# Contrast adjustment rebuilt around three resident 64 KiB-per-partition tiles, with the pixel sum and the final clip divided between Vector and Scalar engines and a hand-fixed issue order

A Trainium2 kernel in Tile, reviewed for correctness before it was run.

## The reference

~~~python
import numpy as np
def setup_inputs():
    batch, c, h, w = 16, 3, 512, 512
    return {
        "x": np.random.rand(batch, c, h, w).astype(np.float32),
        "factor": np.float32(1.5),
    }
def reference(x: np.ndarray, factor: np.float32) -> np.ndarray:
    mean = np.mean(x, axis=(2, 3), keepdims=True)
    return np.clip(mean + factor * (x - mean), 0, 1).astype(np.float32)
import numpy as _np_drawn
_drawn = setup_inputs
def setup_inputs():
    _np_drawn.random.seed(108544168)
    return _drawn()
~~~

## The kernel before

This version passed the check below.

~~~python
from contextlib import ExitStack
import concourse.bass as bass
import concourse.tile as tile
from concourse import bass_utils, mybir
from concourse._compat import with_exitstack
TILE_IMGS = [4] * 11 + [2, 2]
X_BUFS = 5
STORE_ENGINE = "gpsimd"
@with_exitstack
def kernel_body(
    ctx: ExitStack,
    tc: tile.TileContext,
    x: bass.AP,
    factor: float,
    out: bass.AP,
):
    nc = tc.nc
    P = 128
    B, C, H, W = x.shape
    n_img = B * C
    n_pix = H * W
    factor = float(factor)
    f32 = mybir.dt.float32
    assert sum(TILE_IMGS) == n_img
    NMAX = max(TILE_IMGS)
    x_f = x.rearrange("b c h w -> (b c h w)")
    out_f = out.rearrange("b c h w -> (b c h w)")
    wconst = (1.0 - factor) / float(n_pix)
    consts = ctx.enter_context(tc.tile_pool(name="consts", bufs=1))
    blockw = {}
    for N in sorted(set(TILE_IMGS)):
        wt = consts.tile([P, P], f32, name=f"blockw{N}")
        PPI = P // N
        if N == 1:
            nc.gpsimd.memset(wt, wconst)
        else:
            nc.gpsimd.memset(wt, 0.0)
            for b in range(N):
                nc.gpsimd.memset(wt[b * PPI : (b + 1) * PPI, b * PPI : (b + 1) * PPI], wconst)
        blockw[N] = wt
    xpool = ctx.enter_context(tc.tile_pool(name="xpool", bufs=X_BUFS))
    rpool = ctx.enter_context(tc.tile_pool(name="rpool", bufs=12))
    bpool = ctx.enter_context(tc.tile_pool(name="bpool", bufs=12))
    psum = ctx.enter_context(tc.tile_pool(name="psum", bufs=8, space=bass.MemoryType.PSUM))
    if STORE_ENGINE == "sync":
        store_eng = nc.sync
    elif STORE_ENGINE == "act":
        store_eng = nc.scalar
    else:
        store_eng = nc.gpsimd
    pix_off = 0
    for i, N in enumerate(TILE_IMGS):
        FREE = n_pix * N // P
        npix_tile = n_pix * N
        xt = xpool.tile([P, NMAX * n_pix // P], f32, name="xt")[:, :FREE]
        src = bass.AP(tensor=x_f.tensor, offset=pix_off, ap=[[FREE, P], [1, FREE]])
        dst = bass.AP(tensor=out_f.tensor, offset=pix_off, ap=[[FREE, P], [1, FREE]])
        nc.sync.dma_start(out=xt, in_=src)
        rsum = rpool.tile([P, 1], f32)
        nc.vector.tensor_reduce(
            out=rsum,
            in_=xt,
            axis=mybir.AxisListType.X,
            op=mybir.AluOpType.add,
        )
        pbias = psum.tile([P, 1], f32)
        nc.tensor.matmul(pbias, blockw[N], rsum, start=True, stop=True)
        bias = bpool.tile([P, 1], f32)
        nc.scalar.copy(out=bias, in_=pbias)
        nc.scalar.activation(
            out=xt,
            in_=xt,
            func=mybir.ActivationFunctionType.Relu,
            bias=bias,
            scale=factor,
        )
        nc.vector.tensor_scalar(
            out=xt,
            in0=xt,
            scalar1=1.0,
            scalar2=None,
            op0=mybir.AluOpType.min,
        )
        store_eng.dma_start(out=dst, in_=xt)
        pix_off += npix_tile
_INS = ['x', 'factor']
_OUTS = [((16, 3, 512, 512), 'float32')]
_NUMBERS = {'factor': 1.5}
def kernel(**inputs):
    import numpy as _np
    import concourse.bacc as _bacc
    import concourse.tile as _tile
    from concourse import mybir as _mybir
    from concourse.bass_utils import run_bass_kernel_spmd as _run
    nc = _bacc.Bacc("TRN2", target_bir_lowering=False, num_devices=1)
    arrays, args = {}, []
    for name in _INS:
        if name in _NUMBERS:
            args.append(_NUMBERS[name])
            continue
        a = _np.ascontiguousarray(inputs[name])
        if a.dtype.kind in "iu":
            a = a.astype(_np.int64)
        arrays[f"in_{name}_dram"] = a
        args.append(nc.dram_tensor(f"in_{name}_dram", a.shape, _mybir.dt.from_np(a.dtype), kind="ExternalInput").ap())
    for i, (shape, dtype) in enumerate(_OUTS):
        dt = _mybir.dt.from_np(_np.dtype(dtype))
        args.append(nc.dram_tensor(f"out_{i}_dram", shape, dt, kind="ExternalOutput").ap())
    with _tile.TileContext(nc) as tc:
        kernel_body(tc, *args)
    r = _run(nc, [arrays], core_ids=[0])
    got = tuple(r.results[0][f"out_{i}_dram"] for i in range(len(_OUTS)))
    return got[0]
~~~

## The change

The kernel handles eight images per tile, sixteen partitions each, and keeps three whole tiles in SBUF so that loads, compute and stores of neighbouring tiles overlap. Vector sums the first half of each row and Scalar sums the second half through `accum_out`. Five accumulating matmuls against a block-diagonal constant turn the partial sums into a per-partition bias of `(1 - factor) * mean`. Vector then clips `OWN` columns by itself, the remaining chunks go through a Scalar Relu and a Vector min, and interleaved row-halves are stored from the Scalar queue, with the order pinned by `tc.manual_schedule()`.

~~~diff
--- before.py
+++ after.py
@@ -1,12 +1,17 @@
 from contextlib import ExitStack
 import concourse.bass as bass
 import concourse.tile as tile
-from concourse import bass_utils, mybir
+from concourse import mybir
 from concourse._compat import with_exitstack
-TILE_IMGS = [4] * 11 + [2, 2]
-X_BUFS = 5
-STORE_ENGINE = "gpsimd"
+P = 128
+ROW = 16384
+BUFS = 3
+HALF = ROW // 2
+OWN = 3840
+CHUNKS = (4096, 4096, 2816, 1536)
+JUNK = 2048
+PARTS = 2
 @with_exitstack
 def kernel_body(
     ctx: ExitStack,
     tc: tile.TileContext,
@@ -14,76 +19,88 @@
     factor: float,
     out: bass.AP,
 ):
     nc = tc.nc
-    P = 128
+    f32 = mybir.dt.float32
+    Alu = mybir.AluOpType
+    Act = mybir.ActivationFunctionType
     B, C, H, W = x.shape
-    n_img = B * C
-    n_pix = H * W
+    n_img, n_pix = B * C, H * W
+    ppi = n_pix // ROW
+    per_tile = P // ppi
+    n_tiles = n_img // per_tile
+    assert OWN + sum(CHUNKS) == ROW
+    assert ppi * ROW == n_pix and per_tile * n_tiles == n_img
     factor = float(factor)
-    f32 = mybir.dt.float32
-    assert sum(TILE_IMGS) == n_img
-    NMAX = max(TILE_IMGS)
+    wconst = (1.0 - factor) / float(n_pix)
     x_f = x.rearrange("b c h w -> (b c h w)")
     out_f = out.rearrange("b c h w -> (b c h w)")
-    wconst = (1.0 - factor) / float(n_pix)
+    def dram(ap, t, r, parts):
+        return bass.AP(
+            tensor=ap.tensor, offset=(t * P + r) * ROW, ap=[[parts * ROW, P // parts], [1, ROW]]
+        )
     consts = ctx.enter_context(tc.tile_pool(name="consts", bufs=1))
-    blockw = {}
-    for N in sorted(set(TILE_IMGS)):
-        wt = consts.tile([P, P], f32, name=f"blockw{N}")
-        PPI = P // N
-        if N == 1:
-            nc.gpsimd.memset(wt, wconst)
-        else:
-            nc.gpsimd.memset(wt, 0.0)
-            for b in range(N):
-                nc.gpsimd.memset(wt[b * PPI : (b + 1) * PPI, b * PPI : (b + 1) * PPI], wconst)
-        blockw[N] = wt
-    xpool = ctx.enter_context(tc.tile_pool(name="xpool", bufs=X_BUFS))
-    rpool = ctx.enter_context(tc.tile_pool(name="rpool", bufs=12))
-    bpool = ctx.enter_context(tc.tile_pool(name="bpool", bufs=12))
-    psum = ctx.enter_context(tc.tile_pool(name="psum", bufs=8, space=bass.MemoryType.PSUM))
-    if STORE_ENGINE == "sync":
-        store_eng = nc.sync
-    elif STORE_ENGINE == "act":
-        store_eng = nc.scalar
-    else:
-        store_eng = nc.gpsimd
-    pix_off = 0
-    for i, N in enumerate(TILE_IMGS):
-        FREE = n_pix * N // P
-        npix_tile = n_pix * N
-        xt = xpool.tile([P, NMAX * n_pix // P], f32, name="xt")[:, :FREE]
-        src = bass.AP(tensor=x_f.tensor, offset=pix_off, ap=[[FREE, P], [1, FREE]])
-        dst = bass.AP(tensor=out_f.tensor, offset=pix_off, ap=[[FREE, P], [1, FREE]])
-        nc.sync.dma_start(out=xt, in_=src)
-        rsum = rpool.tile([P, 1], f32)
+    xpool = ctx.enter_context(tc.tile_pool(name="xpool", bufs=1))
+    jpool = ctx.enter_context(tc.tile_pool(name="jpool", bufs=1))
+    rpool = ctx.enter_context(tc.tile_pool(name="rpool", bufs=2))
+    bpool = ctx.enter_context(tc.tile_pool(name="bpool", bufs=2))
+    psum = ctx.enter_context(tc.tile_pool(name="psum", bufs=2, space=bass.MemoryType.PSUM))
+    blockw = consts.tile([P, P], f32, name="blockw")
+    nc.gpsimd.memset(blockw, 0.0)
+    for a in range(0, P, 2 * ppi):
+        mid, end = a + ppi, a + 2 * ppi
+        nc.gpsimd.memset(blockw[a:end, mid:end], wconst)
+        nc.gpsimd.memset(blockw[a:mid, mid:end], 0.0)
+        nc.gpsimd.memset(blockw[a:mid, a:mid], wconst)
+    bufs = [xpool.tile([P, ROW], f32, name=f"x{b}") for b in range(BUFS)]
+    def load(t):
+        xt = bufs[t % BUFS]
+        parts = 1 if t == 0 else PARTS
+        for r in range(parts):
+            nc.sync.dma_start(out=xt[r::parts, :], in_=dram(x_f, t, r, parts))
+    def compute(t):
+        xt = bufs[t % BUFS]
+        n_act = (ROW - HALF) // JUNK
+        sums = rpool.tile([P, 1 + n_act], f32, name="sums")
         nc.vector.tensor_reduce(
-            out=rsum,
-            in_=xt,
-            axis=mybir.AxisListType.X,
-            op=mybir.AluOpType.add,
+            out=sums[:, 0:1], in_=xt[:, 0:HALF], axis=mybir.AxisListType.X, op=Alu.add
         )
-        pbias = psum.tile([P, 1], f32)
-        nc.tensor.matmul(pbias, blockw[N], rsum, start=True, stop=True)
-        bias = bpool.tile([P, 1], f32)
+        for j in range(n_act):
+            junk = jpool.tile([P, JUNK], f32, name="junk")
+            a = HALF + j * JUNK
+            nc.scalar.activation(
+                out=junk, in_=xt[:, a : a + JUNK], func=Act.Copy, accum_out=sums[:, 1 + j : 2 + j]
+            )
+        pbias = psum.tile([P, 1], f32, name="pbias")
+        for j in range(1 + n_act):
+            nc.tensor.matmul(pbias, blockw, sums[:, j : j + 1], start=j == 0, stop=j == n_act)
+        bias = bpool.tile([P, 1], f32, name="bias")
         nc.scalar.copy(out=bias, in_=pbias)
-        nc.scalar.activation(
-            out=xt,
-            in_=xt,
-            func=mybir.ActivationFunctionType.Relu,
-            bias=bias,
-            scale=factor,
+        own = xt[:, 0:OWN]
+        nc.vector.tensor_scalar(
+            out=own, in0=own, scalar1=factor, scalar2=bias, op0=Alu.mult, op1=Alu.add
         )
         nc.vector.tensor_scalar(
-            out=xt,
-            in0=xt,
-            scalar1=1.0,
-            scalar2=None,
-            op0=mybir.AluOpType.min,
+            out=own, in0=own, scalar1=0.0, scalar2=1.0, op0=Alu.max, op1=Alu.min
         )
-        store_eng.dma_start(out=dst, in_=xt)
-        pix_off += npix_tile
+        c = OWN
+        for n in CHUNKS:
+            part = xt[:, c : c + n]
+            nc.scalar.activation(out=part, in_=part, func=Act.Relu, bias=bias, scale=factor)
+            nc.vector.tensor_scalar(out=part, in0=part, scalar1=1.0, scalar2=None, op0=Alu.min)
+            c += n
+    def store(t):
+        xt = bufs[t % BUFS]
+        for r in range(PARTS):
+            nc.scalar.dma_start(out=dram(out_f, t, r, PARTS), in_=xt[r::PARTS, :])
+    with tc.manual_schedule():
+        for t in range(min(BUFS, n_tiles)):
+            load(t)
+        for t in range(n_tiles):
+            compute(t)
+            store(t)
+            if t + BUFS < n_tiles:
+                load(t + BUFS)
 _INS = ['x', 'factor']
 _OUTS = [((16, 3, 512, 512), 'float32')]
 _NUMBERS = {'factor': 1.5}
 def kernel(**inputs):
~~~

## The check

The check is the build for the chip, then a run in the instruction-level simulator with its race detector on. The run must end, and the outputs must be finite and agree with the reference within bounds. The ways it can end:

A. it passes
B. a data race: two accesses to the same memory (SBUF, PSUM or DRAM) that nothing orders, a PSUM bank conflict among them
C. a semaphore race: a wait that different increments can meet, or an increment or clear that is not ordered with a wait and can change what the wait sees
D. deadlock or hang: instructions wait on each other for ever, whether the build finds the cycle, the simulator stops, or the run times out
E. NaN or inf turns up in an output or on the way
F. wrong values: finite, but they differ from the reference by more than the check allows
G. a read of memory that was never written or still holds another tile's data, or an access out of bounds
H. the build refuses the kernel: no space, an operand or instruction that the hardware rules do not allow, or a check of the builder such as low-precision accumulation
I. the chip stops the program with an error

## The review, before the run

**Shapes and coverage.** `ppi` = 262144/16384 = 16, `per_tile` = 8 and `n_tiles` = 6. `OWN + sum(CHUNKS)` = 3840 + 12544 = 16384, so every column is clipped once. `n_act` = 4, and the Scalar pieces start at 8192, 10240, 12288 and 14336 and end at 16384. Vector sums columns 0 to 8191, so every pixel is summed once.

**DRAM indexing.** `offset=(t * P + r) * ROW` with row step `parts * ROW` matches `xt[r::parts, :]`. The halves are the even and odd partitions, 64 each. `load(0)` uses one part. Only DMAs use the partition step of two, and they carry it in dim 0. Every compute operand steps one partition.

**Space.** Names separate slots: the old `blockw2` and `blockw4` both lived in a `bufs=1` pool, and that version passed. So `x0`, `x1` and `x2` are separate slots of 64 KiB, 192 KiB in all. Adding junk at 8 KiB, `blockw` at 0.5 KiB and some small tiles gives about 200.7 KiB per partition. The Trainium skill's page "SBUF — State Buffer" gives about 208 KiB usable. PSUM uses two banks.

**`blockw`.** In each 32-row group the first memset fills columns `mid:end` on all 32 rows. The next zeroes them on the upper 16 rows, and the third fills `a:mid` there. The result is 16-wide diagonal blocks. Every start partition is 0, 32, 64 or 96.

**x tiles.** The whole-partition reduce and activations overlap both load halves and so depend on both. In-place work on `own` and `part` follows the reads through matmul, `bias` copy and the consumer. Each store half overlaps all column ranges written by Vector. `load(t + BUFS)` comes after `store(t)` in program order and overwrites the same partitions, so the write-after-read edge exists. If interleaved halves were taken as overlapping, that would only add waits.

**Small tiles.**
- `sums` has column 0 from Vector and columns 1 to 4 from Scalar. All five are written before the five matmuls read them.
- `accum_out` must overwrite its column with this instruction's sum. Separate columns mean no running total is assumed between instructions.
- `pbias` is one accumulation group, `start=j == 0`, alone in its bank. The Trainium skill's page "PSUM — Partial Sum Buffer" requires the first matmul of a group to clear, and it does.
- `junk` has one slot, but only Scalar writes it and nothing reads it.
- `bias`, `sums` and `pbias` have two slots, and every user of trip t precedes trip t+2 in the code.

**Deadlock.** Scalar runs four sums, the copy (needs PE, which needs the Vector reduce), four Relus, then stores (need the Vector mins). Vector runs the reduce, the `own` operations (need the copy), then the mins (need the Relus). Sync loads need old stores. Every wait points backwards in one program order, so there is no cycle.

**Semaphores.** There are 11 loads and 12 stores, all on hardware queues and all synchronised by Tile. No count is written by hand.

**Numerics.** `1.5x - 0.5*mean` clipped to [0,1] equals the reference. `wconst` is -2^-19, which is exact. `own` applies max 0 then min 1; the chunks apply Relu then min 1. All data is fp32.

**Operands.** `scalar1=factor, scalar2=bias` mixes an immediate with an fp32 `[P, 1]` pointer, and only one pointer scalar is present. Copy uses default scale and bias.

**Least trust.** `with tc.manual_schedule():` must keep slot releases and dependency waits while fixing the order. The single `junk` slot is reallocated 24 times inside it. Next come the strided partition slice `xt[r::PARTS, :]`, in the builder and in the race detector, and `accum_out` on Copy. The code shows no concrete fault in any of them.

Chances: A 0.77, B 0.05, C 0.02, D 0.04, E 0.01, F 0.03, G 0.02, H 0.05, I 0.01.

Forecast: A

## The result

The version passed the check. It also gave the right result on a Trainium2 chip.

## Why

The version passed the simulator check and gave the right result on the chip. No variant was run, so the slips below are reasoned from the code and marked "not run".

**Reuse of the x tiles.** `bufs` is built once, so `x0`, `x1` and `x2` stay allocated for the whole kernel. Their reuse rests on tile access history rather than on slot release. The loop calls `load(t + BUFS)` for t = 0, 1 and 2, which brings tiles 3, 4 and 5 into those three buffers. Each call comes after `store(t)`, so the load overwrites rows that an earlier instruction reads, and Tile orders it behind that store. Calling `load` before `store` would make the new tile the one that gets stored, giving finite wrong values (not run).

**In-place work across two engines.** Vector sums columns 0 to 8191, and the first chunk, 3840 to 7935, is then overwritten by Scalar. The second chunk, 7936 to 12031, spans both engines' halves of the sum. The first overwrite of each column takes `bias` as an operand, and the later clip or min of that column follows it. `bias` comes from `pbias`, whose five matmuls read all five columns of `sums`. So no column is changed before both engines have finished summing. Each chunk's Vector min follows its Relu because both write `part`, and the stores follow all of these writes.

**The weight matrix.** For each pair of images the code fills `blockw[a:end, mid:end]`, then zeroes `blockw[a:mid, mid:end]` and fills `blockw[a:mid, a:mid]`. What remains is two 16-by-16 blocks, and every memset starts at partition 0, 32, 64 or 96. Without the zeroing memset, the second image of each pair would also receive the first image's sum. With uniform inputs its bias would move from about -0.25 to about -0.5 (not run).

**Accumulation.** `start=j == 0` clears only on the first of five matmuls. On a chip, with `start=True` on each, `pbias` would hold only the last partial sum (not run). The Scalar sums go to separate columns, so no value has to be carried between activations.

**Space.** Three tiles of 64 KiB, 8 KiB of `junk` and 0.5 KiB of `blockw` come to 200.5 KiB per partition, plus small padded tiles. Usable space is about 208 KiB. A `junk` as wide as `HALF` would take 32 KiB, for a total of 224.5 KiB, which does not fit (not run). This is a likely reason for cutting the Scalar sum into pieces.

**Fixed order.** `manual_schedule` pins the order, so each engine's queue must be workable as written. On Scalar the sums precede the copy, the Relus and then the stores. On Vector the reduce precedes the `own` pair and then the mins. Each wait is for something earlier in the code. The one `junk` slot is reused by the same engine that last wrote it, and no other engine reads it.

**Numerics.** `wconst` is exactly -2^-19, and the rest is fp32. The `own` columns take multiply and add as the two operations of one Vector instruction, while the chunks use Scalar's fused form. The pass shows that these rounding differences fit the bounds.

**Not settled.** The bounds are not printed. Neither is how Tile compares the row sets `xt[0::2]` and `xt[1::2]`: treating them as overlapping would only add waits, and treating them as disjoint is also correct. The inner workings of `manual_schedule` are not shown either.

## On a chip

A simulator pass leaves real timing open; the Trainium skill's page "DMA: Bandwidth & Descriptors" says only the full semaphore increment shows that every DMA byte has landed. Here the reported run on a Trainium2 chip gave a right result, so no timing fault showed in that run; it does not prove that none can occur. Nothing shown says how often it was run.

## The review in hindsight

The forecast was right. The deciding step was the tracing of the x tiles: "`load(t + BUFS)` comes after `store(t)` in program order and overwrites the same partitions, so the write-after-read edge exists." Together with the observation that in-place work follows the reads "through matmul, `bias` copy and the consumer", it argues from lines of code against a race or a stale value on the x tiles. The space sum of about 200.7 KiB answered the space part of the build case.

The place named as least trusted, `with tc.manual_schedule():`, held. The part of that doubt that concerns slots could have been narrowed from the code; whether the block keeps dependency waits could not. The review had already shown that only Scalar writes `junk` and that each engine's order is workable, and the x tiles are never released between trips. One count is slightly loose: 24 `junk` tiles in one slot mean 23 reuses, which changes nothing.

## What to carry to other kernels

When a change replaces rotating pool tiles with a few buffers that live for the whole kernel, check that each reload stands after the last reader of the same buffer in program order. When work is done in place on several engines, find what the first overwrite of each region waits for, and confirm that it depends on every earlier read of that region. Where the order is fixed by hand, walk each engine's queue and confirm that each wait is for something earlier in the code. Add up the bytes per partition before trusting a large tile size.
